# A change to a kernel

A Trainium2 kernel in Tile. Each change is traced through the code before it is run; then its result is given, and at the end why.

## The inputs

From the reference program:

~~~python
D_MODEL = 1024
BATCH = 1
SEQ = 2048
DEPTH = 1
N_HEADS = 16
HEAD_DIM = D_MODEL // N_HEADS
N_MIXERS = 2
CHUNK = 64
LEFT_CHUNKS = 8
BAND = (LEFT_CHUNKS + 1) * CHUNK
REL_CLIP = 128
N_REL = (CHUNK - 1) + REL_CLIP + 1
Q_BLOCK = 128
D_FF = int(math.ceil(D_MODEL * 8 / 3 / 256) * 256)
N_A_LAYERS = (DEPTH + N_MIXERS - 1) // N_MIXERS
RMS_EPS = 1e-6
kernel_name = "hybrid_chunkattn_stickbreak_trunk"
_drawn_inputs = setup_inputs
def setup_inputs(seed: int = 0) -> dict:
    key = jax.random.key(seed)
    ks = jax.random.split(key, 12)
    d, f = D_MODEL, D_FF
    nrm = lambda k, shape, fan: jax.random.normal(k, shape, jnp.float32) * (fan ** -0.5)
    gain = lambda k: 1.0 + 0.02 * jax.random.normal(k, (DEPTH, d), jnp.float32)
    return {
        "x": jax.random.normal(ks[0], (BATCH, SEQ, d), jnp.float32),
        "g_pre_mix": gain(ks[1]),
        "g_post_mix": gain(ks[2]),
        "w_qkv": nrm(ks[3], (DEPTH, d, 3 * d), d),
        "w_o": nrm(ks[4], (DEPTH, d, d), d),
        "rel_bias": 0.5 * jax.random.normal(ks[5], (N_A_LAYERS, N_HEADS, N_REL), jnp.float32),
        "g_pre_ffn": gain(ks[6]),
        "g_post_ffn": gain(ks[7]),
        "w_gate": nrm(ks[8], (DEPTH, d, f), d),
        "w_up": nrm(ks[9], (DEPTH, d, f), d),
        "w_down": nrm(ks[10], (DEPTH, f, d), f),
    }
def setup_inputs(seed=0):
    import zlib
    import numpy as np
    out = dict(_drawn_inputs(seed))
    spreads = {}
    factors = {'g_post_mix': 3.414, 'g_pre_ffn': 3.305, 'g_post_ffn': 4.957}
    for name, (base, spread) in spreads.items():
        noise = np.random.default_rng([zlib.crc32(name.encode()), seed]).standard_normal(out[name].shape)
        drawn = base * np.exp(spread * noise) if base else spread * noise
        out[name] = __import__('jax').numpy.asarray(drawn.astype(out[name].dtype))
    for name, factor in factors.items():
        out[name] = (out[name] * factor).astype(out[name].dtype)
    return out
~~~

## The kernel

This version passes the check below. Parts that the changes do not touch are left out, as marked.

~~~python
from collections import deque
from contextlib import ExitStack
import concourse.bass as bass
import concourse.tile as tile
from concourse import mybir
from concourse._compat import with_exitstack
from concourse.masks import make_identity
F32 = mybir.dt.float32
F32R = mybir.dt.float32r
I32 = mybir.dt.int32
AF = mybir.ActivationFunctionType
ALU = mybir.AluOpType
PSUM = bass.MemoryType.PSUM
DRAM = bass.MemoryType.DRAM
P = 128
D = 1024
SEQ = 2048
# ... lines 18 to 20 left out
KT = D // P
HALF = 512
GROUP = 2 * HALF
NG = SEQ // GROUP
NQ = SEQ // HALF
# ... lines 26 to 32 left out
BLOCKS = ("B11", "B21", "T1", "T2", "B22", "T3", "T4")
FACTOR = {"B11": "A11", "B21": "A12", "T1": "S1", "T2": "S2", "B22": "S4", "T3": "S3", "T4": "A22"}
BLOCK_AT = {"A11": 0, "A21": 1, "A22": 2, "A12": 3}
C512 = 0.216
# ... lines 37 to 50 left out
):
    nc = tc.nc
    pe, act, dve, pool = nc.tensor, nc.scalar, nc.vector, nc.gpsimd
    last_sp, last_pool = [None], [None]
    class sp:
        @staticmethod
        def dma_start(dst, src):
            last_sp[0] = nc.sync.dma_start(dst, src)
    const = ctx.enter_context(tc.tile_pool(name="const", bufs=1))
    dram = ctx.enter_context(tc.tile_pool(name="dram", bufs=1, space=DRAM))
    wp = ctx.enter_context(tc.tile_pool(name="wp", bufs=2))
    hp = ctx.enter_context(tc.tile_pool(name="hp", bufs=2))
    xp = ctx.enter_context(tc.tile_pool(name="xp", bufs=2))
    ps = ctx.enter_context(tc.tile_pool(name="ps", bufs=2, space=PSUM))
    ident = const.tile([P, P], F32, name="ident")
    make_identity(nc, ident)
    neg_half = const.tile([P, 1], F32, name="neg_half")
    dve.memset(neg_half, -0.5)
    ones = const.tile([P, 1], F32, name="ones")
    dve.memset(ones, 1.0)
    gt = const.tile([P, 4, KT], F32, name="gt")
    sp.dma_start(gt, gains)
    PRE_MIX, POST_MIX, PRE_FFN, POST_FFN = range(4)
    x1_d = [dram.tile([P, KT, HALF], F32, name=f"x1_{i}") for i in range(2 * NG)]
    q_d = [[dram.tile([P, 2, HALF], F32, name=f"q_{p}_{n}") for p in range(NPAIR)] for n in range(NQ)]
    k_d = [[dram.tile([P, 2, HALF], F32, name=f"k_{p}_{n}") for p in range(NPAIR)] for n in range(NQ)]
    v_d = [dram.tile([P, 4, D], F32, name=f"v_{n}") for n in range(NQ)]
# ... lines 78 to 83 stand in the diff
    def bias_rows():
        ext = phase["fp"].tile([P, 1024], F32, tag="w4", name="ext", bufs=phase["w4"])[0:NH, 0:EXT]
        dve.memset(ext, 0.0)
        sp.dma_start(ext[:, 64 : 64 + N_REL], rel_bias)
        dve.tensor_copy(
            ext[:, 64 + N_REL :],
# ... lines 90 to 96 stand in the diff
            self = super().__new__(cls, (t[:, 0, :], t[:, 1, :]))
            self.both = t
            return self
    def w_tile(name):
        t = wp.tile([P, 2, 1024], F32R, tag="w", name=f"w_{name}", bufs=4)
        return Parts(t)
    def split_part(hi, lo, raw):
        act.activation(hi, raw, AF.Copy)
        dve.tensor_tensor(lo, raw, hi.bitcast(F32), op=ALU.subtract)
    raws = []
    def fetch():
        n = len(raws)
        if n == len(plan):
# ... lines 110 to 121 stand in the diff
        n = len(ready) - (c > 0)
        if n == len(raws):
            return
        if c == 0:
            ready.append([w_tile(f"{n}_{i}") for i in range(2)])
        split_part(*ready[n][c], raws[n][c])
    taken = [0]
    class Slab:
        def __init__(self, tiles):
            self.tiles = tiles
        def part(self, which, k, c):
            n = (k % 4) * 256
            return self.tiles[k // 4][which][:, n + c.start : n + c.stop]
        def hi(self, k, c=slice(0, 256)):
            return self.part(0, k, c)
        def lo(self, k, c=slice(0, 256)):
            return self.part(1, k, c)
    def take():
        n = taken[0]
        taken[0] += 1
        if len(raws) == n:
            fetch()
        if len(ready) == n:
            part_split(0)
            part_split(1)
        fetch()
        return Slab(ready[n])
    def dense_bank(n):
        if "psf" in phase and n % 2:
            return bank("mm")
        return ps.tile([P, HALF], F32, tag="mm", name="mm")
    def products(pt, a_hi, a_lo, b_hi, b_lo, first, last, go_on=False):
        pe.matmul(pt, a_hi, b_hi, start=first, stop=False, skip_group_check=go_on)
        pe.matmul(pt, a_hi, b_lo, start=False, stop=False, skip_group_check=go_on)
        pe.matmul(pt, a_lo, b_hi, start=False, stop=last, skip_group_check=go_on)
    later = deque()
    credit = [0.0]
    def tick(w):
        credit[0] += w
        while later and credit[0] >= later[0][0]:
            cost, step = later.popleft()
            credit[0] -= cost
            step()
        if not later:
            credit[0] = 0.0
# ... lines 167 to 169 left out
    def behind(w, n, lag, load, use):
        def one(k):
            def go():
                if k < n:
                    load(k)
                if k >= lag:
                    use(k - lag)
            return w * n / (n + lag), go
        return [one(k) for k in range(n + lag)]
    def pause(w):
        return [(w, lambda: None)]
    turn = [0]
    def scratch(name):
        n = turn[0] % (4 + phase.get("tmp", 0))
        turn[0] += 1
        if n >= 4:
            return phase["fp"].tile([P, HALF], F32, tag="tmp", name=name, bufs=phase["tmp"])
# ... lines 187 to 189 left out
    def io(name):
        return xp.tile([P, HALF], F32, tag="io", name=name, bufs=3)
    def row_tile(tag, name):
        return phase["fp" if "fp" in phase else "ap"].tile([P, HALF], F32, tag=tag, name=name, bufs=1)
    def nrm_tile(name):
        return row_tile("nrm", name)
    def add_square(src, total, first, eng=dve, sq=None):
# ... lines 197 to 203 left out
    def rstd_steps(total, dst, wait=8.0, keep=None, bank=None, extra=None, then=None):
        nb = total.shape[-1] // P
        bank = bank or norm_bank
        r = {}
        def by_token():
            pt = bank("pssq")
            for b in range(nb):
                terms = [total] if extra is None else [total, extra]
# ... lines 212 to 220 left out
        def back():
# ... lines 222 to 225 left out
        return [(1.0, by_token)] + pause(wait) + [(1.0, back)]
# ... lines 227 to 249 left out
        steps = [parts] + [lambda: None] * 3 + [added, lambda: None, guess]
# ... lines 251 to 257 left out
        return ps.tile([P, 4, P], F32, tag="mm", name=name)
    def spread(r, dst, bank=norm_bank):
        act.activation(dst, transposed(r, dst.shape[-1] // P, bank), AF.Copy)
    def transposed(r, nb, bank):
        pt = bank("prs")
# ... lines 263 to 265 left out
    def split(hi, lo, src, eng=dve):
        act.activation(hi, src, AF.Copy)
        eng.tensor_tensor(lo, src, hi.bitcast(F32), op=ALU.subtract)
    def hb_tile(n, dtype=F32R, shape=(2, 4, HALF)):
        n_ht[0] += 1
        pool_ = hp if n < 4 else phase["fp"]
        return pool_.tile([P, *shape], dtype, tag=f"hb{n}", name=f"hb{n}_{n_ht[0]}", bufs=1)
    class Cols:
        def __init__(self, slots):
            self.tiles = [hb_tile(n) for n in slots]
        def hi(self, k, c=slice(0, HALF)):
            return self.tiles[k // 4][:, 0, k % 4, c]
        def lo(self, k, c=slice(0, HALF)):
            return self.tiles[k // 4][:, 1, k % 4, c]
    class Post:
        def __init__(self, y, total, gain, res, dst):
            self.y, self.total, self.gain, self.res, self.dst = y, total, gain, res, dst
# ... lines 283 to 295 left out
    SEQ_OF = (1, 0, 2, 3)
    phase = {}
    ats, values, osums = {}, {}, {}
# ... lines 299 to 323 left out
    def emit_qk(n, p, which, src, t=None):
        scale = (0.125, 1.0)[which]
        if t is None:
            t = narrow("t")
        dve.tensor_tensor(t, src, rows_of[n], op=ALU.mult)
        hi, lo = ((emit_room.pop(0) if emit_room else narrow(m)).bitcast(F32R) for m in ("hi", "lo"))
        act.activation(hi, t, AF.Copy, scale=scale)
        dve.scalar_tensor_tensor(lo, t, scale, hi.bitcast(F32), op0=ALU.mult, op1=ALU.subtract)
        for a, part in enumerate((hi, lo)):
# ... lines 333 to 343 left out
    def later_banks():
        stack_s.close()
        phase["pss"] = stack_s.enter_context(tc.tile_pool(name="pss1", bufs=2, space=PSUM, reuse_waits="tile"))
        st_of[:] = [phase["pss"].tile([P, 3 * HALF], F32, name="st", bufs=1)] * 2
        ring.append(phase["pss"].tile([P, HALF], F32, name="tt2", bufs=1))
    class Attend:
        def __init__(self, n, p):
            self.n, self.p = n, p
            self.prev = n > 0
            self.alone = n == SEQ_OF[0]
            self.sc = {}
            self.rest = []
            self.pT = None
        def bank(self, name):
            if self.alone and name != "t5":
                return ps.tile([P, HALF], F32, tag="mm", name="tt")
            if self.alone:
                return ring[0]
            turn_of[0] += 1
            return ring[turn_of[0] % 3]
        def load(self, begin=False):
# ... lines 365 to 393 left out
        def blocks(self, ib):
# ... lines 395 to 397 left out
        def scores(self, ib):
            ap = phase["ap"]
            q, kk = self.q, self.kk
            cols = slice(ib * P, ib * P + P)
# ... lines 402 to 415 left out
            rows = ap.tile([P, 8], F32, tag="rows", name="rows", bufs=4)
# ... lines 417 to 433 left out
        def scaled(self):
            ib, rows, n = self.open
# ... lines 436 to 443 left out
        def transposed(self, ib):
# ... lines 445 to 447 left out
            cols = slice(ib * P, ib * P + P)
            sc = [self.sc.pop((ib, h)) for h in range(2)]
            blocks = self.blocks(ib)
            for h in range(2):
                part = blocks[:4]
# ... lines 453 to 455 left out
                dst = self.pT[:, h, 0 : len(part), cols]
# ... lines 457 to 462 left out
            if self.prev:
                self.rest.append((sc, blocks[4], ib))
        def fifth(self):
            if len(self.rest) < 2:
                return
            tt = self.bank("t5").rearrange("p (h t b) -> p h t b", h=2, t=2)
            for t, (sc, (r, b), ib) in enumerate(self.rest):
                for h in range(2):
                    pe.transpose(tt[:, h, t, :], sc[h][:, b * P : b * P + P], ident)
            cols = slice(self.rest[0][2] * P, self.rest[1][2] * P + P)
            self.rest = []
            with tc.high_priority(offset=400):
                act.activation(self.pT[:, :, 4, cols].rearrange("p h (t b) -> p h t b", t=2), tt, AF.Copy)
        def output(self):
            n, p = self.n, self.p
            v = values[n, p // 2]
            terms = [(0, 4, 0, HALF)]
            for r in range(1, 5 if self.prev else 4):
                if self.prev:
                    terms.append((r, r - 1, 0, r * P))
                if r < 4:
                    terms.append((r, 4 + r, r * P, HALF))
            po = ring[1] if self.alone else self.bank("po")
            for m, (r, kb, c0, c1) in enumerate(terms):
                for h in range(2):
                    c = (p % 2) * P + h * 64
                    pe.matmul(
# ... lines 490 to 511 stand in the diff
                for k in range(KT):
                    products(pt, w.hi(k, c), w.lo(k, c), src.hi(k), src.lo(k), k == 0, k == KT - 1)
                    yield 3 * C512
                    if k == 3 and len(ready) == taken[0] and dt % 2:
                        part_split(0)
                    elif k == KT - 2 and dt % 2 and len(ready) > taken[0]:
                        part_split(1)
                t = io("y")
# ... lines 520 to 525 stand in the diff
            self.slot = dict(zip(("B21", "B22", "T3", "T4", "B11", "T1", "T2"), slots))
            self.r = [const.tile([P, 4], F32, tag="hr", name="hr", bufs=8) for _ in range(2)]
            self.t, self.raw, self.done = {}, {}, set()
        def sums(self, w, on_all=False, which=range(2)):
            steps = []
            if on_all:
                self.rows = []
            for t in which:
                c = {}
                def load(k, t=t, c=c):
                    c[k] = io("sum") if on_all else narrow("sum")
                    sp.dma_start(c[k], self.src[t][:, k, :])
                def use(k, c=c):
                    if k == 0 and on_all:
                        self.total = phase["fp"].tile([P, HALF], F32, tag="tot", name="row", bufs=2)
                        self.rows.append(self.total)
                    elif k == 0:
                        self.total = nrm_tile("total")
                    here = c.pop(k)
                    add_square(here, self.total, k == 0, sq=None if on_all else here)
                steps += behind(w, KT, 2 if on_all else 1, load, use)
                if on_all:
                    steps.append((0.0, lambda t=t: later.extendleft(reversed(root_steps(self.rows[t], 1.5)))))
                    continue
                steps.append((8.0, lambda t=t: rstd_steps(self.total, None, keep=self.r[t])[0][1]()))
            return steps
        def spreads(self):
            self.rows = []
            def one(t):
                row = phase["fp"].tile([P, HALF], F32, tag="tot", name="row", bufs=2)
                self.rows.append(row)
                spread(self.r[t], row)
            return [(1.0, lambda t=t: one(t)) for t in range(2)]
# ... lines 559 to 564 left out
        def put(self, name, k, src, scale=None):
            if name not in self.t:
                self.t[name] = hb_tile(self.slot[name])
            hi, lo = (self.t[name][:, n, k, :] for n in range(2))
            if scale is None:
                split(hi, lo, src)
                return
            act.activation(hi, src, AF.Copy, scale=scale)
            dve.scalar_tensor_tensor(lo, src, scale, hi.bitcast(F32), op0=ALU.mult, op1=ALU.subtract)
        def build(self, part, w, prep, lazy=False):
# ... lines 575 to 582 left out
            def at(name, half, k):
# ... lines 584 to 608 left out
            def t1(k):
                a, b = at("T3", 1, k), at("T3", 0, k)
                prep(1, k, b)
                dve.tensor_tensor(a, a, b, op=ALU.subtract)
                self.put("T1", k, a, gain(k))
# ... lines 614 to 638 left out
            one = {"B11": b11, "B21": b21, "T1": t1, "T2": t2, "B22": b22, "T3": t3_, "T4": t4_}[part]
            def step(k):
                one(k)
                if k == 3:
                    self.done.add(part)
# ... lines 644 to 651 left out
        def all(self, w):
            steps, c = [], {}
            def load(k):
                c[k] = [io("b11"), io("b12"), io("b22"), narrow("b21")]
                each(self.column, k)
            def each(go, k):
                for dst, t, kk in zip(c[k], (0, 1, 1, 0), (k, k, k + 4, k + 4)):
                    go(dst, t, kk)
            def one(k):
                each(self.norm, k)
                b11, b12, b22, b21 = c[k]
                for name, src in (("B11", b11), ("B22", b22), ("B21", b21)):
                    self.put(name, k, src)
            def two(k):
                b11, b12, b22, b21 = c[k]
                t3 = narrow("t3")
                dve.tensor_tensor(t3, b12, b22, op=ALU.subtract)
                dve.tensor_tensor(b12, b11, b12, op=ALU.subtract)
                self.put("T3", k, t3)
                self.put("T1", k, b12)
            def three(k):
                b11, b12, b22, b21 = c.pop(k)
                dve.tensor_tensor(b22, b22, b12, op=ALU.add)
                dve.tensor_tensor(b21, b21, b22, op=ALU.subtract)
                self.put("T2", k, b22)
                self.put("T4", k, b21)
            for k in range(4):
                steps += [(w, lambda k=k, f=f: f(k)) for f in (load, one, two, three)]
            return steps
    NC = NF // 2
    def down_at(c):
# ... lines 683 to 705 stand in the diff
        def ahead(self, u):
            items, loaded, made = self.items, self.loaded, self.made
            while len(loaded) < len(items) and len(loaded) <= u + items[len(loaded)][2]:
                loaded.append(items[len(loaded)][0]())
            while len(made) < len(loaded) and len(made) <= u + items[len(made)][3]:
                made.append(items[len(made)][1](loaded[len(made)]))
        def take(self):
            self.ahead(self.used)
            self.used += 1
            return self.made[self.used - 1]
    sums_d = {}
    def stored_items(src, key, ahead=None):
        def load(n):
            a = FACTOR[n]
            t = phase["fp"].tile([P, 1024], F32, tag="w4", name="raw4", bufs=phase["w4"])
            sp.dma_start(t, src[BLOCK_AT[a]] if a in BLOCK_AT else sums_d[key][a])
            return t
        def make(n, t):
            w = w_tile(f"w{key}_{n}")
            split_part(*w, t)
            return w
        ahead = ahead or {}
        return [(lambda n=n: load(n), lambda t, n=n: make(n, t), *ahead.get(n, (6, 3))) for n in BLOCKS]
    def block_items(src, key, early=True, ahead=None):
        r = {}
        sums_d[key] = {a: dram.tile([P, 1024], F32, name=f"s_{key}_{a}") for a in ("S1", "S2", "S3", "S4")}
        def fetch_(names):
            for a in names:
                r[a] = phase["fp"].tile([P, 1024], F32, tag="w4", name="raw4", bufs=phase["w4"])
                sp.dma_start(r[a], src[BLOCK_AT[a]])
        def sum_(name, to, a, b, op=ALU.add):
            dve.tensor_tensor(r[to], r[a], r[b], op=op)
            last_pool[0] = pool.dma_start(sums_d[key][name], r[to])
        def make(n):
# ... lines 740 to 742 left out
            done = BLOCKS.index(n) - (not early)
# ... lines 744 to 751 left out
        at = {"B11": ("A11", "A12"), "B21": ("A21", "A22")}
        if not early:
            at = {"B11": ("A11",), "B21": ("A12",), "T1": ("A21", "A22")}
        ahead = ahead or {}
# ... lines 756 to 758 left out
    def v_items(g):
        ahead = [{n: (8, 2 + h) for n in BLOCKS} for h in range(2)]
# ... lines 761 to 765 left out
    def down_stream(g, n, c):
        a = FACTOR[n]
        def load():
            raw, cols = narrow("raw_d"), narrow("raw_a")
            sp.dma_start(raw, w_d[BLOCK_AT[a], c] if a in BLOCK_AT else sum_d[a][c])
            sp.dma_start(cols, a_d[g][n][:, c, :])
            return raw, cols
        def make(got):
            raw, cols = got
            hi, lo = (t[:, :HALF] for t in w_tile(f"d{g}_{n}_{c}"))
            split_part(hi, lo, raw)
            t = phase["fp"].tile([P, 2, HALF], F32R, tag="w4", name="a", bufs=phase["w4"])
            split(t[:, 0, :], t[:, 1, :], cols)
            return hi, lo, t
        return load, make, 4, 3
    def bank(name):
        return phase["psf"].tile([P, HALF], F32, tag="pd", name=name, bufs=6)
    def gate_up(g, b):
        big = xp.tile([P, 10, HALF], F32, tag="big", name="terms", bufs=1)
        def product(pts, name, first, after):
            if b.raw:
                b.need(name)
            hi, lo = back.take()
# ... lines 789 to 799 left out
        for c in range(NC):
            p1, p5, u2 = ([big[:, 3 * n + c % 2, :], big[:, 3 * n + 2, :]] for n in range(3))
            t = {}
            if (g, c) == (0, 0):
                p1 = [narrow("p1") for _ in range(2)]
            def copy(pts, dst):
                return lambda i: act.activation(dst[i], pts[i], AF.Copy)
            def put(n):
                sp.dma_start(a_d[g][n][:, c, :], t[n])
# ... lines 809 to 859 left out
    def down(g, store, between=lambda n: None):
        end = g == NG - 1
        p = xp.tile([P, 10, HALF], F32, tag="big", name="terms", bufs=1)
        p1, p5 = ([p[:, 4 * n + d, :] for d in range(4)] for n in range(2))
# ... lines 864 to 866 left out
                bank("pd") if d < 2 or not late else ps.tile([P, HALF], F32, tag="mm", name="pd")
                for d in range(4)
            ]
        def product(pts, first, after, parts=(whole,), tail=2):
# ... lines 871 to 894 left out
        def copy(pts, to):
            return lambda d, _: act.activation(to[d], pts[d], AF.Copy)
        def add(a, b_, op=ALU.add):
            return lambda dst: dve.tensor_tensor(dst, a, b_, op=op)
# ... lines 899 to 937 left out
    class Late:
        def __init__(self, y, gain, res, dst, n=None):
            self.y, self.gain, self.res, self.dst, self.n = y, gain, res, dst, n
        def sums(self, w):
            c = {}
            def load(dt):
                c[dt] = io("y")
                sp.dma_start(c[dt], self.y[:, dt, :])
            def use(dt):
                if dt == 0:
                    self.total = nrm_tile("total")
                add_square(c.pop(dt), self.total, dt == 0)
            return behind(w, KT, 2, load, use)
        def rstd(self, wait):
            return [(0.0, lambda: later.extendleft(reversed(root_steps(self.total, wait))))]
        def rows(self, wait):
            def go():
                self.total = osums[self.n]
                later.extendleft(reversed(rstd_steps(self.total, self.total, wait)))
            return [(0.0, go)]
        def write(self, w, eng=dve, lag=2):
            c = {}
            def load(dt):
                c[dt] = y, res = narrow("y"), io("res")
                sp.dma_start(y, self.y[:, dt, :])
                sp.dma_start(res, self.res[:, dt, :])
# ... lines 964 to 974 left out
        for at, some in steps:
# ... lines 976 to 980 left out
        for at, f in placed:
# ... lines 982 to 986 left out
        p1, z = ([big[:, 4 * n + m, :] for m in range(4)] for n in range(2))
        def put(n, m, u, a, b_, op=ALU.add, eng=act):
            t = narrow("v")
            dve.tensor_tensor(t, a, b_, op=op)
            emit_v(n, m, u, t, eng)
# ... lines 992 to 1021 left out
    def queries_keys(g, b, big, after, during=lambda name, m: None):
# ... lines 1023 to 1040 left out
            def copy(pts, dst):
                return lambda i: act.activation(dst[i], pts[i], AF.Copy)
# ... lines 1043 to 1054 left out
                    pb.extend(ps.tile([P, HALF], F32, tag="mm", name="pb") for _ in range(2))
# ... lines 1056 to 1072 left out
    def project():
        warm = ps.tile([P, HALF], F32, tag="mm", name="warm")
        for _ in range(20):
# ... lines 1076 to 1080 left out
        def build(g, part, w=0.0):
# ... lines 1082 to 1085 left out
        def roots_by_tokens(n, w, back, small=False):
# ... lines 1087 to 1089 left out
            def load(b):
                if b == 0:
                    c["sum"] = const.tile([P, 8], F32, tag="ssq", name="ssq", bufs=2)
                c[b] = io("xt") if small else phase["fp"].tile([P, D], F32, tag="w4", name="xt", bufs=phase["w4"])
                sp.dma_start(c[b], xt[4 * n + b // cuts][:, b % cuts * width : b % cuts * width + width])
# ... lines 1095 to 1107 left out
                    rows_of[n] = phase["fp"].tile([P, HALF], F32, tag="tot", name="row", bufs=2)
# ... lines 1109 to 1123 left out
        for k, (_, f) in enumerate(build(0, "B11")):
# ... lines 1125 to 1134 left out
        for g in range(NG):
# ... lines 1136 to 1141 left out
            def after(name, g=g):
                if g + 1 == NG:
                    if name == "T1":
                        jobs[0].load(True)
                    elif name == "B22":
                        open_attention()
                    elif name == "T3":
                        flat = hb_tile(0, F32).rearrange("d s a c -> d (s a c)")
                        emit_room.extend(flat[:, HALF * m : HALF * m + HALF] for m in range(4))
                    return
                if name == "B11":
                    now(build(1, "L11") + build(1, "L12"))
                elif name == "B21":
                    now(build(1, "L21") + build(1, "L22"))
                elif name == "T1":
                    later.extend(timed((0.5, build(1, "B11", 1.8))))
                elif name == "T4":
                    later.extend(timed(
                        (0.5, build(1, "B21", 2.2)), (11.0, build(1, "T1", 2.5)), (24.0, build(1, "T2", 4.0)),
                        (42.0, build(1, "B22", 2.5)), (53.0, build(1, "T4", 2.5)), (64.0, build(1, "T3", 2.0)),
                    ))
            def during(name, m, g=g):
                t = {("T3", 3): 0, ("T3", 7): 1, ("T4", 3): 2}.get((name, m))
                if g + 1 == NG and t is not None:
                    jobs[0].scores(t)
                    if t < AHEAD - 1:
                        jobs[0].scaled()
            yield from queries_keys(g, groups[g], big, after, during)
    def ffn():
        for g in range(NG):
            i = 2 * g
# ... lines 1173 to 1180 stand in the diff
            yield from gate_up(g, blocks[g])
            drain()
            if g == 0:
                halves = [Late(y_d[t], POST_FFN, x1_d[i + t], out[i + t]) for t in range(2)]
                later.extend(blocks[1].all(12.0))
                def spill(t, dt, here, put):
                    dst = narrow("y")
                    put(dst)
                    sp.dma_start(y_d[t][:, dt, :], dst)
                yield from down(g, spill)
                drain()
                continue
            N = HALF // 2
            y = [hb_tile(4 + t, F32, (KT, HALF)) for t in range(2)]
            res = [hb_tile((6, 0)[t], F32, (KT, HALF)) for t in range(2)]
            total, begun, last_sq, rows_ = [], set(), {}, [None, None]
            for t in range(2):
                sp.dma_start(res[t], x1_d[i + t])
                total.append(phase["fp"].tile([P, HALF], F32, tag="tot", name="total", bufs=2))
            def keep(t, dt, here, put):
                put(y[t][:, dt, here])
                if t == 0 and dt == KT - 1:
                    last_sq[here.start] = narrow("sq")[:, : here.stop - here.start]
                    act.activation(last_sq[here.start], y[t][:, dt, here], AF.Square)
                else:
                    add_square(y[t][:, dt, here], total[t][:, here], t not in begun)
# ... lines 1207 to 1210 left out
            def finish(r, here, n):
                w = here.stop - here.start
                r = r.rearrange("p (o t) -> p o t", o=1).to_broadcast([P, 2, w])
                def one(k, eng):
                    a, b_ = (v[:, k : k + 2, here] for v in (y[0], res[0]))
                    dve.tensor_tensor(a, a, r, op=ALU.mult)
                    eng.tensor_tensor(b_, b_, a, op=ALU.add)
                    sp.dma_start(out[i][:, k : k + 2, here], b_)
                return [lambda k=k: one(k, pool if k < KT - 2 * n else dve) for k in range(0, KT, 2)]
            def roots(here, then):
                return rstd_steps(
                    total[0][:, here], None, 3.0, extra=last_sq[here.start], then=then,
                    bank=lambda name: bank(name).rearrange("p (a b) -> p a b", a=4),
                )
            def ended(n):
                if n == 0:
                    post = Post([y[1][:, dt, :] for dt in range(KT)], total[1], POST_FFN, res[1], out[i + 1])
                    later.extend(pause(6.0) + rstd_steps(post.total, post.total, 5.0) + post.finish(2.0, 2))
                    return
                drain()
                first, second = slice(0, N), slice(N, HALF)
                def hold(m):
                    return lambda r: rows_.__setitem__(m, r)
                if n == 1:
                    later.extend(pause(1.0) + roots(first, hold(0)))
                    return
                def end():
                    for step in finish(rows_[0], first, 3):
                        step()
                    for step in finish(rows_[1], second, 2):
                        step()
                later.extend(roots(second, hold(1)) + [(0.0, end)])
            yield from down(g, keep, ended)
            drain()
    def open_ffn(n):
        phase["w4"], phase["tmp"] = ((8, 3), (6, 5))[n]
# ... lines 1247 to 1253 stand in the diff
    for g in range(NG):
        items.extend(v_items(g))
# ... lines 1256 to 1262 stand in the diff
    back = Stream(items)
    stack_a, stack_s, stack_f = ExitStack(), ExitStack(), [ExitStack(), ExitStack()]
    ctx.enter_context(tc.manual_schedule(engines={mybir.EngineType.PE}))
    jobs = [Attend(n, p) for n in SEQ_OF for p in range(NPAIR)]
    AHEAD = 3
    def open_attention():
        drain()
        stack_f[0].close()
        phase.clear()
        phase["ap"] = stack_a.enter_context(tc.tile_pool(name="ap", bufs=2, reuse_waits="tile"))
        phase["psa"] = stack_a.enter_context(tc.tile_pool(name="psa", bufs=2, space=PSUM, reuse_waits="tile"))
        phase["pss"] = stack_s.enter_context(tc.tile_pool(name="pss0", bufs=2, space=PSUM, reuse_waits="tile"))
        first_banks()
        with tc.high_priority(offset=300):
            jobs[1].load()
    open_ffn(0)
    sums_, done = weight_sums(), 0.0
    for c in project():
        tick(c / (3 * C512))
        done += c / (3 * C512)
        if 350.0 < done and done % 8.0 < 1.0:
            next(sums_, None)
    drain()
    lates = [Late(o_d[n], POST_MIX, x[n], x1_d[n], n) for n in range(NQ)]
    work, owed, left = iter(()), [0.0], [0.0]
    def fill(t):
        owed[0] += t
        while owed[0] > 0:
            c = next(work, None)
            if c is None:
                owed[0] = 0.0
                return
            left[0] -= c
            owed[0] -= c
            tick(c / (3 * C512))
    slots = 4 * len(jobs)
    per = slots // NQ
    def ahead(t):
        if t == per:
            later_banks()
        if t < slots:
# ... lines 1304 to 1309 stand in the diff
            fill(0.5 * share)
            low = jobs[t // 4 - 1].output()
            if t % per == 0:
                low()
                low = lambda: None
                n = t // per - 1
# ... lines 1316 to 1321 stand in the diff
                    later.extend(blocks[0].sums(2.0, which=[SEQ_OF[n - 1]]))
        if t == 16:
            fetch()
# ... lines 1325 to 1330 stand in the diff
            jobs[(t + AHEAD - 1) // 4].scaled()
        ahead(t + AHEAD)
        if t > 0 and t % 4 == 0:
            low()
        fill(share if t % 4 < 3 else 0.5 * share)
# ... lines 1336 to 1355 stand in the diff
    ))
    done = 0.0
    for c in ffn():
        tick(c / (3 * C512))
        done += c / (3 * C512)
        if 40.0 < done and done % 8.0 < 1.0:
            next(sums_, None)
    drain()
    stack_f[1].close()
_INS = ["x", "xt", "gains", "w_qk", "w_v", "w_o", "rel_bias", "w_gu", "w_d"]
def _layout(inputs):
    import numpy as np
    a = {k: np.asarray(v) for k, v in inputs.items()}
    def rows(w):
        return np.transpose(w.reshape(-1, P, w.shape[1]), (1, 0, 2))
    wqkv, wo, wg, wu, wd = (rows(a[n][0]) for n in ("w_qkv", "w_o", "w_gate", "w_up", "w_down"))
    def blocks(a, b):
# ... lines 1373 to 1401 left out
def kernel(**inputs):
# ... lines 1403 to 1406 left out
    arrays, args = {}, []
    laid = _layout(inputs)
    for name in _INS:
        v = np.ascontiguousarray(laid[name])
        arrays[f"in_{name}"] = v
        args.append(nc.dram_tensor(f"in_{name}", v.shape, mybir.dt.from_np(v.dtype), kind="ExternalInput").ap())
# ... lines 1413 to 1418 left out
~~~

## The check

Each version is built for the chip and then run in the instruction-level simulator with its race detector on. The run must end, and the outputs must be finite and agree with the reference within bounds. A version can fail by a data race, a semaphore race, a deadlock, NaN or inf, wrong values, a read of memory that it has not written, or a refusal by the build. The simulator fills memory that was never written with NaN and refuses most reads of bytes that still belong to an earlier tile. Tile gives a tile its slot at its first write; tiles of one tag take their slots in the order in which the code first writes them, while other ready work may be reordered; a deadlock over slots is found when the kernel is built.

## Change 1, to the kernel above

~~~diff
--- before.py
+++ after.py
@@ -78,6 +78,9 @@
     o_d = [dram.tile([P, KT, HALF], F32, name=f"o_{n}") for n in range(NQ)]
     y_d = [dram.tile([P, KT, HALF], F32, name=f"y_{i}") for i in range(2)]
     a_d = [{n: dram.tile([P, NF // 2, HALF], F32, name=f"a{n}_{g}") for n in BLOCKS} for g in range(NG)]
+    at_d = dram.tile([P, KT, HALF], F32, name="at")
+    p1_d = dram.tile([P, 4, HALF], F32, name="p1")
+    sum_o = {n: [dram.tile([P, 1024], F32, name=f"o_{n}_{c}") for c in range(2)] for n in ("S1", "S2", "S3", "S4")}
     sum_d = {n: dram.tile([NF // 2, P, HALF], F32, name=f"d_{n}") for n in ("S1", "S2", "S3", "S4")}
     n_ht = [0]
     ext_d = dram.tile([NH, EXT], F32, name="ext_d")
@@ -90,7 +93,9 @@
             ext[:, 63 + N_REL : 64 + N_REL].to_broadcast([NH, EXT - 64 - N_REL]),
         )
         sp.dma_start(ext_d, ext)
-    plan = [w_o[c] for c in range(4)] * NQ
+    halves_of = [w_o[c][:, n : n + 1024] for c in range(4) for n in (0, 1024)]
+    o_at = {n: [halves_of[i], halves_of[i + 2]] for n, i in (("A11", 0), ("A12", 1), ("A21", 4), ("A22", 5))}
+    plan = [halves_of[2 * c : 2 * c + 2] for c in range(4)] * (NQ - 2) + [o_at["A11"], o_at["A12"], sum_o["S1"]]
     ready = []
     class Parts(tuple):
         def __new__(cls, t):
@@ -110,12 +115,11 @@
             return
         parts = []
         for c in range(2):
-            here = slice(c * 1024, c * 1024 + 1024)
             if "fp" in phase:
                 part = phase["fp"].tile([P, 1024], F32, tag="w4", name=f"raw_{n}_{c}", bufs=phase["w4"])
             else:
                 part = phase["ap"].tile([P, 1024], F32, tag="raw", name=f"raw_{n}_{c}", bufs=2)
-            sp.dma_start(part, plan[n][:, here])
+            sp.dma_start(part, plan[n][c])
             parts.append(part)
         raws.append(parts)
     def part_split(c):
@@ -490,22 +494,29 @@
                         po[heads[h], c0:c1], v[:, kb, c : c + 64], self.pT[:, h, r, c0:c1],
                         start=m == 0, stop=m == len(terms) - 1,
                     )
+            if n == SEQ_OF[-1]:
+                if p == 0:
+                    ats[n] = hb_tile(2, F32, (KT, HALF))
+                with tc.high_priority(offset=400):
+                    act.activation(ats[n][:, p, :], po, AF.Copy)
+                return lambda: None
             if p == 0:
                 ats[n] = Cols(((0, 1), (2, 3))[SEQ_OF.index(n) % 2])
             with tc.high_priority(offset=400):
                 act.activation(ats[n].hi(p), po, AF.Copy)
+            if n == SEQ_OF[-2]:
+                t = io("at")
+                act.activation(t, po, AF.Copy)
+                sp.dma_start(at_d[:, p, :], t)
             def low():
                 with tc.high_priority(offset=400):
                     dve.tensor_tensor(ats[n].lo(p), po, ats[n].hi(p).bitcast(F32), op=ALU.subtract)
             return low
     def o_quarter(n):
         src = ats[n]
-        last = n == SEQ_OF[-1]
         osums[n] = row_tile("osum", f"osum_{n}") if SEQ_OF.index(n) % 2 else const.tile([P, HALF], F32, name=f"osum_{n}", tag="osum", bufs=1)
         for d2 in range(KT // 2):
             w = take()
-            if last and d2 == KT // 2 - 1:
-                back.ahead(-2)
             for dt in (2 * d2, 2 * d2 + 1):
                 pt = dense_bank(dt)
                 c = slice((dt % 2) * P, (dt % 2) * P + P)
@@ -520,6 +531,134 @@
                 act.activation(t, pt, AF.Copy)
                 sp.dma_start(o_d[n][:, dt, :], t)
                 add_square(pt, osums[n], dt == 0)
+    def o_first(src):
+        for half in range(2):
+            w = take()
+            for d in range(4):
+                pt = dense_bank(d)
+                if half:
+                    p1 = io("p1")
+                    sp.dma_start(p1, p1_d[:, d, :])
+                for k in range(4):
+                    hi, lo = w.tiles[d // 2]
+                    c = slice(k * 256 + d % 2 * P, k * 256 + d % 2 * P + P)
+                    products(pt, hi[:, c], lo[:, c], src.hi(4 * half + k), src.lo(4 * half + k), k == 0, k == 3)
+                    yield 3 * C512
+                    if (d, k) == (2, 3):
+                        part_split(0)
+                    elif (d, k) == (3, 2):
+                        part_split(1)
+                if half:
+                    dve.tensor_tensor(p1, p1, pt, op=ALU.add)
+                    sp.dma_start(o_d[SEQ_OF[-2]][:, d, :], p1)
+                else:
+                    t = io("y")
+                    act.activation(t, pt, AF.Copy)
+                    sp.dma_start(p1_d[:, d, :], t)
+    class Columns:
+        def __init__(self):
+            self.at2 = hb_tile(3, F32, (KT, HALF))
+            self.at3 = None
+            self.t = {}
+        def load(self, half):
+            here = slice(4 * half, 4 * half + 4)
+            sp.dma_start(self.at2[:, here, :], at_d[:, here, :])
+        def t1(self, k):
+            dve.tensor_tensor(self.at2[:, k, :], ats[SEQ_OF[-1]][:, k, :], self.at2[:, k, :], op=ALU.subtract)
+        def others(self, k, which=range(3)):
+            at2, at3 = self.at2, ats[SEQ_OF[-1]]
+            if 0 in which:
+                dve.tensor_tensor(at2[:, k, :], at3[:, 4 + k, :], at2[:, k, :], op=ALU.subtract)
+            if 1 in which:
+                dve.tensor_tensor(at2[:, 4 + k, :], at2[:, 4 + k, :], at2[:, k, :], op=ALU.subtract)
+            if 2 in which:
+                dve.tensor_tensor(at3[:, k, :], at3[:, k, :], at3[:, 4 + k, :], op=ALU.subtract)
+        def put(self, name, k):
+            slot, src, at, sign = {
+                "T1": (0, self.at2, k, 1), "T2": (1, self.at2, k, 1), "T4": (6, self.at2, 4 + k, 1),
+                "T3": (4, ats[SEQ_OF[-1]], k, 1), "B22": (5, ats[SEQ_OF[-1]], 4 + k, -1),
+            }[name]
+            if name not in self.t:
+                self.t[name] = hb_tile(slot)
+            hi, lo = (self.t[name][:, n, k, :] for n in range(2))
+            if sign > 0:
+                split(hi, lo, src[:, at, :])
+                return
+            act.activation(hi, src[:, at, :], AF.Copy, scale=-1.0)
+            dve.scalar_tensor_tensor(lo, src[:, at, :], -1.0, hi.bitcast(F32), op0=ALU.mult, op1=ALU.subtract)
+    def o_items():
+        def load(src):
+            t = phase["fp"].tile([P, 1024], F32, tag="w4", name="raw4", bufs=phase["w4"])
+            sp.dma_start(t, src)
+            return t
+        def make(name, t):
+            w = w_tile(f"o_{name}")
+            split_part(*w, t)
+            return w
+        return [
+            (lambda src=src: load(src), lambda t, n=n, c=c: make(f"{n}_{c}", t), 6, 3)
+            for n, both in (("S2", sum_o["S2"]), ("S3", sum_o["S3"]), ("S4", sum_o["S4"]), ("A22", o_at["A22"]))
+            for c, src in enumerate(both)
+        ]
+    def o_rest(cols):
+        first, second = SEQ_OF[-2:]
+        banks_y = [ps.tile([P, HALF], F32, tag="mm", name="pd") for _ in range(2)] + [bank("pd") for _ in range(2)]
+        banks_x = [bank("pd") for _ in range(4)]
+        terms = {}
+        def product(pts, name, begin, slab, after):
+            b = cols.t[name]
+            for d in range(4):
+                if d % 2 == 0:
+                    hi, lo = slab[d // 2] if slab else back.take()
+                elif slab and d == 3:
+                    back.ahead(-2)
+                for k in range(4):
+                    c = slice(k * 256 + d % 2 * P, k * 256 + d % 2 * P + P)
+                    products(
+                        pts[d], hi[:, c], lo[:, c], b[:, 0, k, :], b[:, 1, k, :],
+                        begin and k == 0, k == 3, not begin,
+                    )
+                    yield 3 * C512
+                after(d)
+        def one(d):
+            return terms["one"][:, d, :]
+        def two(d):
+            return terms["one"][:, 4 + d, :]
+        def three(d):
+            return terms["two"][:, d, :]
+        def store(n, dt, t):
+            sp.dma_start(o_d[n][:, dt, :], t)
+        def begin():
+            terms["one"] = hb_tile(3, F32, (KT, HALF))
+            sp.dma_start(terms["one"][:, 0:4, :], p1_d)
+        def second_terms():
+            terms["two"] = hb_tile(2, F32, (KT, HALF))
+        def after_t2(d):
+            dve.tensor_tensor(two(d), one(d), banks_x[d], op=ALU.subtract)
+        def after_t3(d):
+            dve.tensor_tensor(three(d), banks_x[d], one(d), op=ALU.subtract)
+            dve.tensor_tensor(three(d), three(d), banks_y[d], op=ALU.add)
+            store(second, 4 + d, three(d))
+        def after_b22(d):
+            dve.tensor_tensor(two(d), two(d), banks_y[d], op=ALU.subtract)
+            store(second, d, two(d))
+        def after_t4(d):
+            dve.tensor_tensor(one(d), banks_x[d], one(d), op=ALU.subtract)
+            store(first, 4 + d, one(d))
+        def put(name):
+            return [(1.0, lambda k=k: cols.put(name, k)) for k in range(4)]
+        later.extend(
+            put("T2") + put("T4") + [(0.0, begin)] + put("T3") + put("B22") + [(0.0, second_terms)]
+        )
+        slab = take().tiles
+        back.ahead(-4)
+        yield from product(banks_y, "T1", True, slab, lambda d: None)
+        while "two" not in terms:
+            later.popleft()[1]()
+        yield from product(banks_x, "T2", True, None, after_t2)
+        yield from product(banks_x, "T3", False, None, after_t3)
+        yield from product(banks_y, "B22", False, None, after_b22)
+        yield from product(banks_x, "T4", False, None, after_t4)
     class Blocks:
         def __init__(self, src, gain, slots):
             self.src, self.gain = src, gain
@@ -683,23 +822,25 @@
         return {n: w_d[BLOCK_AT[n], c] for n in BLOCK_AT}, {n: sum_d[n][c] for n in sum_d}
     units = [down_at(c) for c in range(NC)]
     def weight_sums():
-        def long(t):
-            return t.rearrange("(a b) c -> a (b c)", b=2)
-        def copy(to, a):
+        def long(t, wide):
+            return t.rearrange("(a b) c -> a (b c)", b=2) if wide else t
+        def copy(to, a, wide):
             with tc.issue_after(last_sp[0].ins):
-                last_sp[0] = nc.sync.dma_start(long(to), long(a), max_dma_last_dim=8192)
-        def add(to, a):
+                last_sp[0] = nc.sync.dma_start(long(to, wide), long(a, wide), max_dma_last_dim=8192)
+        def add(to, a, wide):
             with tc.issue_after(last_pool[0].ins):
-                pool.dma_start(long(to), long(a), accum_op=ALU.add, max_dma_last_dim=8192)
-        steps = [[] for _ in range(4 * len(units) + 16)]
-        for u, (src, dst) in enumerate(units):
+                pool.dma_start(long(to, wide), long(a, wide), accum_op=ALU.add, max_dma_last_dim=8192)
+        both = [({n: o_at[n][c] for n in o_at}, {n: sum_o[n][c] for n in sum_o}) for c in range(2)]
+        steps = [[] for _ in range(4 * len(units) + 24)]
+        for u, (src, dst) in enumerate(both + units):
             at = 8 * (u // 2) + u % 2
+            wide = u >= 2
             for n, (to, a) in enumerate((("S1", "A21"), ("S3", "A11"), ("S2", "A11"), ("S4", "A12"))):
-                steps[at + 2 * n].append((copy, dst[to], src[a]))
+                steps[at + 2 * n].append((copy, dst[to], src[a], wide))
             for n, to, a in ((2, "S1", src["A22"]), (4, "S2", dst["S1"]), (5, "S3", src["A21"]), (7, "S4", dst["S2"])):
-                steps[at + 2 * n].append((add, dst[to], a))
+                steps[at + 2 * n].append((add, dst[to], a, wide))
         for step in steps:
-            yield [f(to, a) for f, to, a in step]
+            yield [f(*args) for f, *args in step]
     class Stream:
         def __init__(self, items):
             self.items, self.loaded, self.made, self.used = items, [], [], 0
@@ -1173,8 +1314,8 @@
             if g == 0:
                 later.extend(pause(12.0))
                 for n in (NQ - 2, NQ - 1):
-                    later.extend(lates[n].rows(5.0) + lates[n].write(12.0))
-                later.extend(pause(24.0) + blocks[1].sums(10.0, True))
+                    later.extend(lates[n].sums(5.0) + lates[n].rstd(1.5) + lates[n].write(10.0))
+                later.extend(pause(16.0) + blocks[1].sums(10.0, True))
             else:
                 for late in halves:
                     later.extend(late.sums(10.0) + late.rstd(1.5) + late.write(14.0))
@@ -1247,7 +1388,7 @@
         phase["fp"] = stack_f[n].enter_context(tc.tile_pool(name=f"fp{n}", bufs=2, reuse_waits="tile"))
         phase["psf"] = stack_f[n].enter_context(tc.tile_pool(name=f"psf{n}", bufs=2, space=PSUM, reuse_waits="tile"))
     blocks = [
-        Blocks([x1_d[2 * g + t] for t in range(2)], PRE_FFN, ((0, 3, 5, 4, 6, 1, 2), (0, 1, 2, 3, 4, 5, 6))[g])
+        Blocks([x1_d[2 * g + t] for t in range(2)], PRE_FFN, ((5, 3, 0, 1, 4, 2, 6), (5, 2, 6, 3, 1, 0, 4))[g])
         for g in range(NG)
     ]
     front, items = None, []
@@ -1256,7 +1397,7 @@
         for c in range(NPAIR // 2):
             ahead = {"B11": (6, 2), "T1": (6, 2)} if c == 0 else None
             items.extend(stored_items(w_qk[c], f"q{c}", ahead) if g else block_items(w_qk[c], f"q{c}", True, ahead))
-    front, items = Stream(items), []
+    front, items = Stream(items), o_items()
     for g in range(NG):
         items.extend(i for c in range(NC) for i in (stored_items if g else block_items)(w_gu[c], f"g{c}"))
         items.extend(down_stream(g, n, c) for n in down_order(g) for c in range(NC))
@@ -1304,6 +1445,7 @@
             jobs[t // 4].scores(t % 4)
             if t % 4 == 3 and t // 4 + 2 < len(jobs):
                 jobs[t // 4 + 2].load()
+    cols = None
     for t in range(slots):
         share = left[0] / max(per - t % per - 1, 1)
         if t > 0 and t % 4 == 0:
@@ -1316,6 +1458,10 @@
                 fill(1e9)
                 drain()
                 work, left[0] = o_quarter(SEQ_OF[n]), KT * KT * 3 * C512
+                if n == NQ - 2:
+                    work, left[0] = o_first(ats[SEQ_OF[n]]), left[0] / 2
+                    cols = Columns()
+                    cols.load(0)
                 if n > 0:
                     late = lates[SEQ_OF[n - 1]]
                     later.extend(pause(5.0) + late.rows(4.0) + late.write(3.0, pool, 1))
@@ -1325,6 +1471,19 @@
         elif t in (20, 22):
             part_split(t // 2 - 10)
         job = jobs[t // 4]
+        if cols is not None:
+            s = t % per
+            if s == 6:
+                cols.load(1)
+            if s in (5, 9, 13, 17):
+                cols.t1(s // 4 - 1)
+            elif s in (18, 19, 22, 23):
+                cols.put("T1", (18, 19, 22, 23).index(s))
+            elif s in (21, 25, 29):
+                cols.others(s // 4 - 5, (0,))
+            elif s in (26, 27, 30):
+                cols.others((26, 27, 30).index(s), (1, 2))
+            tick(1.0)
         job.transposed(t % 4)
         job.fifth()
         if t + AHEAD - 1 < slots:
@@ -1336,20 +1495,21 @@
     jobs[-1].output()()
     fill(1e9)
     drain()
+    cols.others(3)
     stack_s.close()
     stack_a.close()
     phase.clear()
     open_ffn(1)
     first = lambda part, w: blocks[0].build(part, w, lambda t, k, x_: blocks[0].norm(x_, t, k))
-    for part in ("L11", "L21", "L12", "L22"):
-        first(part, 0.0)[0][1]()
-        if part == "L11":
-            fetch()
-    later.extend(blocks[0].spreads() + timed(
-        (3.0, first("B11", 2.5)), (15.0, first("B21", 2.5)), (28.0, first("T1", 4.0))
-    ))
-    for c in o_quarter(NQ - 1):
+    work, done = o_rest(cols), 0.0
+    for c in work:
+        if done == 0.0:
+            later.extend(blocks[0].spreads() + timed(
+                (0.0, first("L11", 0.0)), (0.0, first("L12", 0.0)), (16.0, first("L21", 0.0)), (16.0, first("L22", 0.0)),
+                (31.0, first("B11", 2.5)), (47.0, first("B21", 2.5)), (57.0, first("T1", 2.0)),
+            ))
         tick(c / (3 * C512))
+        done += 1.0
     drain()
     later.extend(timed(
         (0.5, first("T2", 3.0)), (13.0, first("B22", 2.0)), (22.0, first("T4", 2.0)), (31.0, first("T3", 1.0)),
~~~

### Trace

1. The diff, hunk by hunk.
- New DRAM tiles `at_d` [P,8,512], `p1_d` [P,4,512], `sum_o[S1..S4][0..1]` [P,1024].
- `plan` becomes lists of two halves: 8 dense slabs, then A11, A12, `sum_o["S1"]` (11 entries); `fetch` reads `plan[n][c]`.
- `output`: quarter 3 goes to one F32 `hb2` tile; quarter 2 is also stored to `at_d` through `io`, a second ACT read of `po`.
- `o_quarter` loses `back.ahead(-2)`.
- New `o_first`, `Columns` (tags `hb0`..`hb6`), `o_items` (tags `w4`, `w`), `o_rest` (PSUM `mm` ×2, `pd` ×6).
- `weight_sums`: two `sum_o` units first, 8 more steps.
- `ffn`: `lates[2]`, `lates[3]` use `sums` and `rstd`.
- New `Blocks` slots; `back` starts with 8 `o_items`.
- The attention loop calls `cols` at fixed `s`; the tail runs `o_rest`.

2. Is the algebra right? B11=at2[0:4], B21=at2[4:8], B12=at3[0:4], B22=at3[4:8].
- T1=B12−B11, T2=B22−T1, T4=B21−T2, T3=B12−B22, "B22"=−B22.
- The sums are S1=A21+A22, S3=A11+A21 (copy and add only), S2=A11+S1, S4=A12+S2. The layout of `w_o` in `_layout` is in lines left out.
- Winograd needs S2=S1−A11=A21+A22−A11. With stored blocks a11, a12, a21, a22 and additions only, a sign must sit in the stored data: `w_d` can carry one, `w_o` is also used densely by `o_quarter` and cannot.

3. The outputs with unsigned blocks, A11, A12, A21, A22, P1=A11·B11.
- C11 = P1 + A12·B21. Right.
- `after_t2`: two = P1 − S2·T2. Then two − (S1·T1 − S4·B22) is stored as C12.
- The B11 coefficient: T2 = B22−B12+B11, T1 = B12−B11. This gives A11 − S2 + S1 = A11 − (A11+S1) + S1 = 0. Right.
- B12: +S2 − S1 = A11. B22: −S2 + S4 = A12. So C12 = A11·B12 + A12·B22. Right; the doubt of step 2 is corrected, this is a sign variant needing no stored sign.
- C22 = S2T2 + S3T3 − P1 + S1T1. B11: S2 − A11 − S1 = 0. B12: −S2+S3+S1 = A21. B22: S2 − S3 = A22. Right.
- C21 = S2T2 + S3T3 + A22T4 − P1. B11: S2 − A22 − A11 = A21. B21: A22. B12: −S2+S3+A22 = 0. B22: S2−S3−A22 = 0. Right.
- The item order S2, S3, S4, A22 matches T2, T3, B22, T4.

4. Indices of `o_at`. Slab c holds output columns 256c.., half 0 is k 0..3, half 1 is k 4..7 (`tiles[k // 4]`). A11 = halves 0, 2 (c 0, 1; half 0); A12 = 1, 3; A21 = 4, 6; A22 = 5, 7. The slice `k * 256 + d % 2 * P` of `tiles[d // 2]` matches `Slab.part`.

5. Timing of `cols`. `w_qk[c]` runs over NPAIR//2 and `hi(p)` spans 8 rows, so NPAIR=8, slots=128, per=32. `cols` is made at t=96, after job 23 has stored `at_d[:, 7]`. Row p of at3 is written at s=4(p+1): rows 0..6 at s=4..28, row 7 after the loop.
- `t1(0..3)` at s=5, 9, 13, 17 reads rows written at 4, 8, 12, 16.
- `put("T1")` at s=18, 19, 22, 23 for k=0..3; `others(k,(0,))` overwrites at2[k] at s=21, 25, 29 for k=0, 1, 2, each after its put, and reads at3 rows 4, 5, 6 written at 20, 24, 28.
- `others(.., (1, 2))` at s=26 (k=0), 27 (k=1), 30 (k=2) follow their step 0; `others(3)` follows row 7. Every read has a writer.

6. One-slot tags during quarter 3. `ats[2]` holds `hb0`, `hb1`; `ats[0]` held `hb2`, `hb3` and `fill(1e9)` at t=96 finishes its readers. `at2` takes `hb3` at t=96, at3 takes `hb2` at s=4. T1 first writes `hb0` at s=18, and the half-0 products of `o_first` must precede. Work is 32 yields spread by `share` over 30 slots; half 0 is 16 yields. With 0.5 share at s%4==0 added and halved at s%4==3, each four slots yield about four; by s=18 about 17 or 18 are issued, so the last reader of `hb0` (yield 16) comes first. The margin is thin. Even a late PE reader would wait on nothing that needs T1.

7. The `take` chain. Takes 0..7 are dense. In `o_first` half 0 (take 8, fetch 9), `part_split(0)` at (2,3) has n=9, splits; `part_split(1)` n=10−1=9. Half 1 (take 9, fetch 10) splits slab 10. `w` has 4 slots: the tile of slab 9 part 0 replaces slab 7's, free. In `o_rest`, take 10: `len(raws)`=11, `fetch` returns. Was `sum_o["S1"]` written before fetch 10? Units 0, 1 sit at steps 0..15 of `weight_sums`, advanced in `project` after done>350; S4's add is step 14/15. The number of advances depends on the left-out length of `project`; the author moved these units first, and `project` is several hundred ticks past 350 at one step per 8.

8. `w` slots in `o_rest`. Slab 10 holds two. `back.ahead(-4)` loads items 0..2 and makes none (0 <= −1 false). At d=3, `ahead(-2)` loads to 4, makes items 0, 1 into slab 9's slots. `take` u=0 makes items up to 3: item 2 replaces slab 10 part 0, item 3 part 1, both read already. u=1 makes item 4, replacing item 0, whose readers d=0, 1 are issued. One take per tile keeps four live. `w4` has 6 slots: u=0 loads items up to 6; item 6 replaces item 0's raw, split already. The `first("L..")` loads sit in left-out lines.

9. `hb` slots in the tail. T2 `hb1`, T4 `hb6`, `begin` takes `hb3` after T2 and T4 consumed at2; `hb2` after T3 and B22 consumed at3. Blocks[0] slots: B11=4, B21=5, T1=2. T3 in `hb4` is read in yields 33..48, B22 in `hb5` 49..64, `three` in `hb2` ends at 48. The queue holds 16 cost units of puts, 2 of spreads, then B11 at 31: about 49, B21 about 65, T1 about 75. Each follows its last reader. The forced `popleft` at yield 16 keeps credit near 1 at most, which shifts this by little.

10. PSUM. `banks_y` and `banks_x` take 2 `mm` + 6 `pd`, all 8 banks, live until B22 and T4 end. `spreads` calls `spread(..., bank=norm_bank)`; the printed line `ps.tile([P, 4, P], F32, tag="mm", name=name)` appears to be `norm_bank`. The spreads run at about yield 17..18, taking a third `mm` tile while both slots (bufs=2) hold `banks_y[0..1]`. These are first written in T1 and read again by PE in B22 (yield 49+). The PE schedule is manual (`manual_schedule(engines={PE})`), so the spread's transpose stands before the B22 matmuls in PE order, and needs a slot released only after them. The lines of `norm_bank` before that return (251 to 257) and of `transposed` are left out; a branch to `pd` would meet the same state, six of six held. Either tag closes a cycle: transpose waits for slot, slot waits for later PE matmuls.

11. Operands. Each new DVE op has at most one PSUM input; `three += banks_y` reads T1's result after its `stop`, before B22 adds to the bank with `skip_group_check`. Legal.

12. Weighing. Algebra, indices and SBUF slots close. Step 10 stands: a PSUM tile is requested while all eight banks are held by tiles with later PE users, on every schedule. The doubt is whether left-out lines give `spread` another bank; none is free. Forecast: a slot deadlock found at build.

Verdict before the run: it deadlocks (chance of passing: 14 in 100).

### Result

The version deadlocked.

~~~text
DeadlockException: Deadlock detected!
Tile hb1_38_9870 (needed by I-9871, InstDMACopy from kernel.py::58) is waiting for a slot of tag 'hb1' of pool 'hp' (bufs=1); all of that tag's slots are held by hb1_31_9679.
Tile prs_9787 (needed by I-9788, InstMatmult from kernel.py::268) is waiting for a slot of tag 'mm' of pool 'ps' (bufs=2); all of that tag's slots are held by pd_9662, pd_9663.
Tile w_o_S4_0_9828 (needed by I-9829, InstActivation from kernel.py::109) is waiting for a slot of tag 'w' of pool 'wp' (bufs=4); all of that tag's slots are held by w_o_S2_0_9745, w_o_S2_1_9748, w_o_S3_0_9777, w_o_S3_1_9780.
Tile raw4_9897 (needed by I-9898, InstDMACopy from kernel.py::58) is waiting for a slot of tag 'w4' of pool 'fp1' (bufs=6); all of that tag's slots are held by raw4_9743, raw4_9773, raw4_9775, raw4_9826, raw4_9857, raw4_9859.
If the tiles on a line above must be live at the same time, raise bufs= for their tag or give some of them another tag.
  line 1574, in kernel: with tile.TileContext(nc) as tc:
~~~

## Trying a fix

Step 10 found it: `prs_9787` is the spread's transpose, and its two `mm` slots belong to `pd_9662` and `pd_9663`, the first tiles of `banks_y`. The `hb1`, `w` and `w4` lines follow from the halted PE. The spreads must precede T1's first matmul.

~~~diff
--- before.py
+++ after.py
@@ -1502,8 +1502,10 @@
     open_ffn(1)
     first = lambda part, w: blocks[0].build(part, w, lambda t, k, x_: blocks[0].norm(x_, t, k))
+    for _, go in blocks[0].spreads():
+        go()
     work, done = o_rest(cols), 0.0
     for c in work:
         if done == 0.0:
-            later.extend(blocks[0].spreads() + timed(
+            later.extend(pause(2.0) + timed(
                 (0.0, first("L11", 0.0)), (0.0, first("L12", 0.0)), (16.0, first("L21", 0.0)), (16.0, first("L22", 0.0)),
                 (31.0, first("B11", 2.5)), (47.0, first("B21", 2.5)), (57.0, first("T1", 2.0)),
~~~

The transposes of both spreads now stand before every matmul of `o_rest` in PE order, and each `mm` tile is free once ScalarE has copied it. `pause(2.0)` replaces the two steps of cost 1.0, so the loads into `hb0` and `hb1` keep their places behind T1 and T2. The two `tot` rows live slightly longer. A hidden fault in the left-out builds or in the new `Blocks` slots remains the main risk; a pass is likelier than not. Chance of passing: 77 in 100.

The patched version passed the check.

The run confirms the cause and shows no second fault in the simulator; the patched version was not run on a chip. The patch cures the fault; the transposes no longer stand among the matmuls of `o_rest`. "The spreads must precede T1's first matmul" is too strong: `spread` accepts another `bank`, and three `pd` slots were still unwritten at yields 17 and 18, where the spreads stood. That the `L` loads fill `hb0` and `hb1` rests on left-out lines of `build`; the message shows only a DMA that needs `hb1`. Whether `pause(2.0)` was needed was not tested alone.

## Why change 1 failed

A slot is released after its tile's last user; with `tc.manual_schedule(engines={mybir.EngineType.PE})`, a PE instruction must not wait for a slot whose release needs an instruction behind it in PE order. Before the change the spreads ran beside `o_quarter`, whose bank is freed after each `dt`.

On a chip. The build stops while the instructions are being ordered, so no program exists and nothing reaches a chip.

The trace in hindsight. Step 10 decided it: both `mm` slots held, and `spread` asking for a third `mm` tile ahead of the B22 matmuls in PE order. It rested on left-out lines of `norm_bank` and `transposed`; the message confirms the tag. One phrase there is loose: "read again by PE in B22"; PE accumulates into these banks, and DVE reads them in `after_t3` and `after_b22`.

Steps 10 and 12 were wrong that all six `pd` slots were held and no bank was free: a tile gets its slot at its first write, and at yields 17 and 18 only `banks_y[2]`, `banks_y[3]` and `banks_x[0]` had been written there, so the cycle closes on tag `mm` alone.

Step 7 guessed that `sum_o["S1"]` is written before fetch 10, and step 6 called the `hb0` margin thin; the patch touches neither, so the pass of the patched version settles both for the simulator. Step 2 left open the unprinted `w_o` layout, which the same pass bears out. Its claim that a sign must sit in the stored data was false, as step 3 found.

Step 9 was wrong that a forced `popleft` acts at yield 16: the sixteen puts cost 16, so the tick after that yield already runs `second_terms`, and the `while` loop finds nothing to do. Its slot order does not depend on it.

To carry over. When a change holds PSUM tiles across several accumulation passes, count the slots held per tag and check every queued step that runs in that span for a request on the same tag. With PE order fixed, a PE instruction that waits for a slot freed only after later PE instructions closes a cycle.
